# A change to a kernel

A Trainium2 kernel in raw Bass. Each change is traced through the code before it is run; then its result is given, and at the end why.

## The inputs

From the reference program:

~~~python
D_MODEL = 1024
BATCH = 1
SEQ = 1024
DEPTH = 1
GRID_W = 64
CTX_LEN = 256
EPS = 1e-6
ROPE_THETA = 10000.0
Q_BLOCK = 128
BRANCH_WIDTH = D_MODEL // 2
N_BRANCH = 3
DA_HEADS = 4
DA_V_DIM = BRANCH_WIDTH // DA_HEADS
DA_QK_DIM = DA_V_DIM // 2
POOL_WINDOWS = (2, 4, 8, 16)
POOL_GROUPS = 4
POOL_GROUP = BRANCH_WIDTH // POOL_GROUPS
WA_HEAD_DIM = 64
WA_HEADS = BRANCH_WIDTH // WA_HEAD_DIM
WA_KV_HEADS = 2
WA_GROUP = WA_HEADS // WA_KV_HEADS
WA_WINDOW = 128
WA_BLOCK = 128
D_FF = ((8 * D_MODEL + 3 * 256 - 1) // (3 * 256)) * 256
IN_SPLITS = (
    DA_HEADS * 2 * DA_QK_DIM,
    DA_HEADS * 2 * DA_QK_DIM,
    DA_HEADS * DA_V_DIM,
    BRANCH_WIDTH,
    WA_HEADS * WA_HEAD_DIM,
    WA_KV_HEADS * WA_HEAD_DIM,
    WA_KV_HEADS * WA_HEAD_DIM,
    N_BRANCH * D_MODEL,
)
kernel_name = 'hybrid_diffattn_pool_swa_adaln_block'
_drawn_inputs = setup_inputs
def setup_inputs(seed: int = 0) -> dict:
    key = jax.random.key(seed)
    ks = jax.random.split(key, 17)
    def nrm(k, shape, s):
        return jax.random.normal(k, shape, jnp.float32) * s
    return {
        'x': nrm(ks[0], (BATCH, SEQ, D_MODEL), 1.0),
        'c': nrm(ks[1], (BATCH, D_MODEL), 1.0),
        'ctx': nrm(ks[2], (BATCH, CTX_LEN, D_MODEL), 1.0),
        'c_ctx': nrm(ks[3], (D_MODEL,), 1.0),
        'w_ada': nrm(ks[4], (DEPTH, D_MODEL, 6 * D_MODEL), 0.5 * D_MODEL ** -0.5),
        'b_ada': nrm(ks[5], (DEPTH, 6 * D_MODEL), 0.02),
        'norm_g': 1.0 + nrm(ks[6], (DEPTH, 4, D_MODEL), 0.02),
        'w_in': nrm(ks[7], (DEPTH, D_MODEL, IN_WIDTH), D_MODEL ** -0.5),
        'da_lambda': nrm(ks[8], (DEPTH, 4, DA_QK_DIM), 0.1),
        'da_subln_g': 1.0 + nrm(ks[9], (DEPTH, DA_V_DIM), 0.02),
        'pool_w': nrm(ks[10], (DEPTH, POOL_GROUPS, POOL_GROUP, POOL_GROUP), POOL_GROUP ** -0.5),
        'pool_scale': 1.0 + nrm(ks[11], (DEPTH, BRANCH_WIDTH), 0.02),
        'wa_sink': nrm(ks[12], (DEPTH, WA_HEADS), 0.5),
        'w_branch': nrm(ks[13], (DEPTH, N_BRANCH, BRANCH_WIDTH, D_MODEL), BRANCH_WIDTH ** -0.5),
        'w_out': nrm(ks[14], (DEPTH, D_MODEL, D_MODEL), D_MODEL ** -0.5),
        'w_ffn_in': nrm(ks[15], (DEPTH, D_MODEL, 2 * D_FF), D_MODEL ** -0.5),
        'w_ffn_out': nrm(ks[16], (DEPTH, D_FF, D_MODEL), D_FF ** -0.5),
    }
def setup_inputs(seed=0):
    import zlib
    import numpy as np
    out = dict(_drawn_inputs(seed))
    spreads = {}
    factors = {'norm_g': 4.145, 'da_lambda': 5.024, 'da_subln_g': 8.0, 'pool_scale': 8.0, 'wa_sink': 8.0}
    for name, (base, spread) in spreads.items():
        noise = np.random.default_rng([zlib.crc32(name.encode()), seed]).standard_normal(out[name].shape)
        drawn = base * np.exp(spread * noise) if base else spread * noise
        out[name] = jnp.asarray(drawn.astype(out[name].dtype))
    for name, factor in factors.items():
        out[name] = (out[name] * factor).astype(out[name].dtype)
    return out
~~~

## The kernel

This version passes the check below. Parts that the changes do not touch are left out, as marked.

~~~python
import math
from contextlib import ExitStack
import numpy as np
import concourse.bass as bass
from concourse import mybir
F32 = mybir.dt.float32
F32R = mybir.dt.float32r
BF16 = mybir.dt.bfloat16
ALU = mybir.AluOpType
ACT = mybir.ActivationFunctionType
AX = mybir.AxisListType
P = 128
D = 1024
SEQ = 1024
# ... lines 15 to 19 left out
HALF = 512
NH = SEQ // HALF
GRID_W = 64
# ... lines 23 to 33 left out
D_FF = ((8 * D + 3 * 256 - 1) // (3 * 256)) * 256
FC = D_FF // P
# ... lines 36 to 46 left out
class Chain:
    def __init__(self, eng, sem, base=0):
        self.eng, self.sem, self.base, self.n = eng, sem, base, 0
# ... lines 50 to 52 left out
    def settle(self):
        self.eng.wait_ge(self.sem, self.base + self.n)
# ... lines 55 to 70 left out
def mixer_in(nc, sem, block, banks, io, keep):
# ... lines 72 to 76 left out
    UN = [(c, k) for c in range(3) for k in range(KC)]
    CH = [range(0, 4), range(4, 8), range(8, 10)]
    PAIRS = "ggrgrururgrgr" + "g" * 7
    NP = len(PAIRS)
    order = {kind: [p for p in range(NP) if PAIRS[p] == kind] for kind in "gru"}
    before = lambda kinds, p: sum(PAIRS[i] in kinds for i in range(p))
    assert [len(order[k]) for k in "gru"] == [12, 6, 2]
    with ExitStack() as ctx:
        sb = lambda n, s, d=F32: ctx.enter_context(nc.sbuf_tensor(n, s, d))
# ... lines 86 to 136 left out
        rows = spare[0:2, 512:1024].rearrange("p (a n) -> p a n", a=2)
# ... lines 138 to 140 left out
        small_in, x_in = sem("in_small"), {c: sem(f"in_x{c}") for c in (1, 2)}
# ... lines 142 to 161 left out
        table_in, rot_ready, rx_ready, rx_hi, rx_lo = (sem(f"pr_{n}") for n in ("table", "rot", "rx", "rx_hi", "rx_lo"))
# ... lines 163 to 186 left out
        def _(sp):
# ... lines 188 to 206 left out
            sp.dma_start(xt[1][:], xv[:, 4:8, :]).then_inc(x_in[1], 16)
            sp.wait_ge(turned, 8)
            sp.dma_start(xt[2][:, 0:2, :], cv).then_inc(x_in[2], 16)
# ... lines 210 to 255 left out
            for p in range(NP):
# ... lines 257 to 281 left out
                if PAIRS[p] != "r":
                    dst = io["gates"].rearrange("i m p n -> (i m) p n") if PAIRS[p] == "g" else io["u"]
                    first = 2 * before(PAIRS[p], p)
                    if PAIRS[p] == "g":
                        sp.wait_ge(sigmoids, 3 * before("g", p) + 2)
# ... lines 287 to 289 left out
                    if PAIRS[p] == "g":
                        sp.wait_ge(sigmoids, 3 * before("g", p) + 3)
# ... lines 292 to 389 left out
        def source(p, i):
            left, right = raw[p % 2]
# ... lines 392 to 394 left out
        def _(act):
            def statistics(c):
                a, b = CH[c][0], CH[c][-1] + 1
                if c:
                    act.wait_ge(x_in[c], 16)
# ... lines 400 to 540 left out
            def upper_left(p):
                act.wait_ge(acc_done, p * PRODUCTS + 4)
                if PAIRS[p] == "r":
                    act.wait_ge(rope_out[0], 32 * (before("r", p) + 1))
                    act.activation(xr[0][:, 0:HALF], banks[4 * (p % 2)], ACT.Copy).then_inc(c11, 1)
                else:
                    act.wait_ge(ost_out[0], 16 * before("gu", p))
# ... lines 548 to 598 left out
        def low_part(eng, u):
# ... lines 600 to 602 left out
            eng.wait_ge(hi_ready, u + 1)
            eng.tensor_tensor(h_lo[:, k, t0:t0 + w], src, h_hi[:, k, t0:t0 + w].bitcast(F32), ALU.subtract)\
               .then_inc(lo_ready[u % 2], 1)
        def moving_lo(eng, name, b, src, k):
            eng.wait_ge(cut_hi[name], k + 1)
            part = src[:, k, :].rearrange("p (a n) -> p a n", a=2) if b is T4 else src[:, k, :]
            eng.tensor_tensor(at_k(b, k)[1], part, at_k(b, k)[0].bitcast(F32), ALU.subtract).then_inc(cut_lo[name], 1)
# ... lines 610 to 651 left out
        def _(v):
            ch = Chain(v, dve)
            def copy_rows(k):
# ... lines 655 to 657 left out
                v.tensor_copy(rows[:, k % 2, :], row_bank(k)[0:2, 0:2 * P]).then_inc(row_ready, 1)
# ... lines 659 to 743 left out
            def s13(p):
                left, right = raw[p % 2]
# ... lines 746 to 748 left out
                v.tensor_tensor(s3[:], left[:, 0:KH], right[:, 0:KH], ALU.subtract).then_inc(s_ready, 1)
                v.wait_ge(s_ready, p * 4 + 1)
                v.tensor_tensor(right[:, 0:KH], right[:, 0:KH], right[:, KH:KC], ALU.add).then_inc(s_ready, 1)
            def s2(p):
                left, right = raw[p % 2]
                v.wait_ge(w_lo_ready, p * PRODUCTS + 1)
                v.wait_ge(s_ready, p * 4 + 2)
                v.tensor_tensor(left[:, 0:KH], right[:, 0:KH], left[:, 0:KH], ALU.subtract).then_inc(s_ready, 1)
            def s4(p):
                left, right = raw[p % 2]
                v.wait_ge(w_lo_ready, p * PRODUCTS + 4)
                v.wait_ge(s_ready, p * 4 + 3)
                v.tensor_tensor(left[:, KH:KC], left[:, KH:KC], left[:, 0:KH], ALU.subtract).then_inc(s_ready, 1)
# ... lines 762 to 794 left out
            def target(p, row, half):
                if PAIRS[p] == "r":
                    v.wait_ge(rope_out[row], 32 * (before("r", p) + 1 - row))
                    return xr[row][:, half * HALF:(half + 1) * HALF]
                v.wait_ge(ost_out[row], 16 * before("gu", p))
# ... lines 800 to 902 left out
def load_head(io, sp, h, buffers, landed):
    q, k, ks, val = buffers
    split = lambda tile, part: io["qk"][tile, part].rearrange("(s d) n -> d s n", d=HD)
    for part, a in ((0, 0), (1, HD)):
        sp.dma_start(q[a:a + HD].bitcast(F32), split(h, part)[:, :, 0:SEQ]).then_inc(landed, 16)
        sp.dma_start(k[a:a + HD].bitcast(F32), split(DA_HEADS + h, part)).then_inc(landed, 16)
        sp.dma_start(ks[a:a + HD].bitcast(F32), split(DA_HEADS + h, 1 - part)).then_inc(landed, 16)
    sp.dma_start(val, io["vals"][h].rearrange("t p n -> p t n")).then_inc(landed, 16)
# ... lines 911 to 913 left out
def load_window_qk(io, sp, kv, buffers, landed):
    qs, k_st, k_sw = buffers
    k = io["qk"][12]
    for dst, a, part in ((k_st, 0, 0), (k_st, HD, 1), (k_sw, 0, 1), (k_sw, HD, 0)):
        for d0, s0, w in ((0, SEQ, CTX), (CTX, 0, SEQ)):
            sp.dma_start(dst[a:a + HD, d0:d0 + w].bitcast(F32), k[part, kv * HD:(kv + 1) * HD, s0:s0 + w]).then_inc(landed, 16)
    for n in range(2):
        for part, a in ((0, 0), (1, HD)):
            src = io["qk"][8 + 2 * kv + n, part].rearrange("(s d) n -> d s n", d=HD)
            sp.dma_start(qs[n][a:a + HD, :, 0:SEQ].bitcast(F32), src[:, :, 0:SEQ]).then_inc(landed, 16)
def diff(nc, sem, block, banks, io, keep):
    psum, ident, neg_lam, o, ss = keep["psum"], keep["ident"], keep["neg_lam"], keep["o"], keep["o_ss"]
    TILES = DA_HEADS * TL
    LAG_TURN, LAG_AV = 2, 3
    COLS = [(0, HALF), (HALF, HALF), (2 * HALF, TOK - 2 * HALF)]
    with ExitStack() as ctx:
        sb = lambda n, s, d=F32: ctx.enter_context(nc.sbuf_tensor(n, s, d))
# ... lines 931 to 951 left out
        u_in, u_used, piece_used, pool_step = sem("da_u_in"), sem("da_u_used"), sem("da_piece_used"), sem("da_pool")
# ... lines 953 to 962 left out
        RING = ("last", "low", "high")
        KEYS = {"low": range(0, 4), "high": range(4, 8), "last": range(8, TT)}
        STEPS = TILES + LAG_AV
        def slot(i, what):
# ... lines 967 to 969 left out
        def _(sp):
# ... lines 971 to 983 left out
            for g in range(G):
# ... lines 985 to 989 left out
                sp.dma_start(upad[:, PAD:PAD + SEQ], io["u"][g]).then_inc(u_in, 16)
                sp.dma_start(inv[:], io["inv_count"][g:g + 1, :].to_broadcast([P, SEQ])).then_inc(u_in, 16)
# ... lines 992 to 996 left out
            for j in range(2):
                sp.dma_start(keep["stage"][j][:], io["late"][:, j * D:(j + 1) * D]).then_inc(stage_in, 16)
# ... lines 999 to 1012 left out
        def _(pool):
# ... lines 1014 to 1017 left out
            for g, w in enumerate(POOL_WINDOWS):
                pool.wait_ge(u_in, 32 * (g + 1))
# ... lines 1020 to 1024 left out
                other = win[i]
# ... lines 1026 to 1043 left out
        def _(pe):
# ... lines 1045 to 1071 left out
            def products(t, bank):
# ... lines 1073 to 1190 left out
def load_window_keys(io, sp, kv, dst, w, first, landed):
    k = io["qk"][12]
    for tile, a, part in ((dst[0], 0, 0), (dst[0], HD, 1), (dst[1], 0, 1), (dst[1], HD, 0)):
        sp.dma_start(tile[a:a + HD].bitcast(F32), k[part, kv * HD:(kv + 1) * HD, first:first + w]).then_inc(landed, 16)
def window(nc, sem, block, banks, io, keep):
# ... lines 1196 to 1198 left out
    UN = WA_KV * KU
# ... lines 1200 to 1205 left out
    with ExitStack() as ctx:
        sb = lambda n, s, d=F32: ctx.enter_context(nc.sbuf_tensor(n, s, d))
# ... lines 1208 to 1248 left out
        STEPS = UN + 3
# ... lines 1250 to 1269 left out
        def slot(what, u, part=0):
# ... lines 1271 to 1281 left out
        def _(sp):
            def load_v(kv, landed):
                v = io["vals"][DA_HEADS].rearrange("t p (g d) -> g p t d", g=WA_KV)[kv]
                sp.dma_start(val[kv][:, 2:TT, :], v[:, 0:TL, :]).then_inc(landed, 16)
                sp.dma_start(val[kv][:, 0:2, :], v[:, TL:TT, :]).then_inc(landed, 16)
# ... lines 1287 to 1315 left out
        def _(pe):
# ... lines 1317 to 1357 left out
            def products(u):
# ... lines 1359 to 1512 left out
        def _(pool):
            pool.wait_ge(*att["products"])
# ... lines 1515 to 1658 left out
def merge(nc, sem, block, banks, io, keep):
    y_hi, y_lo, m = keep["y_hi"], keep["y_lo"], keep["m"]
    psum, first, done = keep["psum"], keep["merge_first"], keep["branches"]
    with ExitStack() as ctx:
        sb = lambda n, s, d=F32: ctx.enter_context(nc.sbuf_tensor(n, s, d))
        w_raw, w_in = keep["b_raw"], keep["b_in"]
# ... lines 1665 to 1672 left out
        keep["merge"] = {"rows": (m_ready, KC), "early_rows": (m_ready, KC - 1), "products": (acc_done, 3 * KC),
# ... lines 1674 to 1676 left out
        def _(sp):
            for j in range(2):
                sp.dma_start(keep["stage"][j][:], io["w_out"][j * P:(j + 1) * P, :]).then_inc(keep["o_in"][j], 16)
            sp.wait_ge(*done["rows"])
            for j in range(2):
                sp.dma_start(g[j][:], gates[j]).then_inc(g_in[j], 16)
            for t in range(2, KC):
# ... lines 1684 to 1688 left out
                sp.dma_start(w_raw[j][:], io["w_br"][t]).then_inc(w_in[j], 16)
# ... lines 1690 to 1692 left out
        def _(pe):
            first["product"](pe, 2)
            for t in range(1, KC):
                pe.wait_ge(w_lo_ready, t)
                for a, i in enumerate(order(t)):
# ... lines 1698 to 1711 left out
        def _(act):
            act.wait_ge(*done["rows"])
            for t in range(1, KC):
                act.wait_ge(w_in[t % 2], 16 * (t // 2 + 1))
                if t >= 3:
                    act.wait_ge(acc_done, 3 * (t - 1))
                act.activation(w_hi[t % 2][:], w_raw[t % 2][:], ACT.Copy).then_inc(w_hi_ready, 1)
        @block.gpsimd
        def _(pool):
            for t in range(1, KC):
# ... lines 1722 to 1725 left out
                pool.tensor_tensor(w_lo[t % 2][:], w_raw[t % 2][:], w_hi[t % 2][:].bitcast(F32), ALU.subtract).then_inc(w_lo_ready, 1)
        @block.vector
        def _(v):
            ch = Chain(v, dve)
            for t in range(KC):
                out = m[:, t, :]
                v.wait_ge(g_in[t % 2], 16 * (t // 2 + 1))
                for a, i in enumerate(order(t)):
# ... lines 1734 to 1745 left out
def residual_ffn_in(nc, sem, block, banks, io, keep):
# ... lines 1747 to 1751 left out
    stage = keep["stage"]
    with ExitStack() as ctx:
        sb = lambda n, s, d=F32: ctx.enter_context(nc.sbuf_tensor(n, s, d))
        w_in = keep["o_in"] + [sem(f"rs_w_in{j}") for j in range(2, 6)]
        before, passed, m_first = keep["merge"], sem("rs_passed"), sem("rs_m_first")
# ... lines 1757 to 1766 left out
        w_raw = [w[:] for w in stage] + [keep["o_raw"][:, j, :] for j in range(4)]
        x_in, x_out = ([sem(f"rs_{n}{j}") for j in range(2)] for n in ("x_in", "x_out"))
# ... lines 1769 to 1772 left out
        chunk_done, part_hi, part_lo, t2_sum, t4_sum = (sem(f"rs_{n}") for n in ("chunk", "part_hi", "part_lo", "t2_sum", "t4_sum"))
# ... lines 1774 to 1779 left out
        raw = [[stage[j][:].rearrange("p (k c) -> p k c", c=P) for j in range(2)], [own_raw[:, j, :, :] for j in range(2)]]
# ... lines 1781 to 1800 left out
        t2b_lo_ready = sem("fi_t_lo_T2b")
        f_out = [sem(f"fi_f_out{j}") for j in range(2)]
        f_sums, fs_out = sem("fi_f_sums"), sem("fi_fs_out")
        f_sum = [h2[:, KH + n, 0:HALF] for n in range(4)]
        w_ff = io["w_ff"]
# ... lines 1806 to 1812 stand in the diff
            return slice((t - FH) * P, (t - FH + 1) * P)
        def second_half(t):
            return slice(t * P, (t + 1) * P)
        def turned_x(t, k):
            return banks[4 + 2 * (t % 2) + k // 4][:, (k % 4) * P:(k % 4 + 1) * P]
# ... lines 1818 to 1820 left out
        def sums(i):
            return {1: 2, 2: 1, 4: 3, 5: 4}.get(i)
        def pairs(eng, step, own=1):
            for p in range(1, own):
                step(p, p)
            with eng.Fori((own - 1) // 2, FC // 2 - 1) as it:
                for j in range(2):
                    step(it * 2 + (1 + j), 1 + j)
            step(FC - 1, FC - 1)
        @block.sync
        def _(sp):
            sp.wait_ge(*before["cleared"])
            sp.sem_inc(passed, 1)
            sp.wait_ge(*before["branch0"])
            for k in FIRST[2:]:
                if PLACE[k] < 2:
                    sp.wait_ge(w_lo_ready, PLACE[k] + 1)
                sp.dma_start(w_raw[PLACE[k]], io["w_out"][k * P:(k + 1) * P, :]).then_inc(w_in[PLACE[k]], 16)
            sp.wait_ge(*before["rows"])
            for t in range(2):
                sp.dma_start(x[t][:], io["x"][t * P:(t + 1) * P, :]).then_inc(x_in[t], 16)
# ... lines 1842 to 1844 left out
            for t in range(TL):
                if t >= 2:
                    sp.wait_ge(x_out[t % 2], 16 * (t // 2))
                    sp.wait_ge(xn_ready, t - 1)
                    sp.dma_start(x[t % 2][:], io["x"][t * P:(t + 1) * P, :]).then_inc(x_in[t % 2], 16)
# ... lines 1850 to 1869 left out
            def store_sums(j):
                sp.wait_ge(f_sums, j * 4 + 4)
                sp.dma_start(io["fs"][j], h2[:, KH:KC, 0:HALF]).then_inc(fs_out, 16)
            step(0, 0)
            with sp.Fori(0, FC // 2 - 2) as it:
                for j in range(2):
                    step(it * 2 + (1 + j), 1 + j)
                    if j == 0:
                        store_sums(it)
            step(FC - 3, FC - 3)
            store_sums(FC // 2 - 2)
# ... lines 1881 to 1890 stand in the diff
            keep["store_last_sums"] = lambda sp: store_sums(FC // 2 - 1)
        @block.tensor
        def _(pe):
            BANK = (0, 2, 3, 0, 1, 2, 3)
            ONTO = (3, 5, 6)
            def turn(t):
# ... lines 1897 to 1899 left out
                else:
                    pe.wait_ge(*before["banks"][2 + t])
# ... lines 1902 to 1911 left out
            pe.wait_ge(*before["cleared"])
            pe.sem_inc(passed, 1)
            for t in range(TL):
# ... lines 1915 to 1918 left out
                if t < 2:
                    pe.wait_ge(*before["banks"][t])
# ... lines 1921 to 1976 left out
            with pe.Fori(1, FC // 2 - 1) as it:
                for j in range(2):
                    step(it * 2 + (1 + j), 3 + j)
            step(FC - 1, FC - 1)
        @block.scalar
        def _(act):
# ... lines 1983 to 2034 left out
            act.wait_ge(*before["cleared"])
            act.sem_inc(passed, 1)
            act.wait_ge(*before["branch2"])
            for k in FIRST:
                if k == FIRST[2]:
                    act.wait_ge(*before["branch0"])
                    act.wait_ge(*before["early_rows"])
                    act.activation(m_hi[0][:, 0:KC - 1, :], m[:, 0:KC - 1, 0:P], ACT.Copy).then_inc(m_first, 1)
                if k == KC - 1:
                    act.wait_ge(*before["products"])
                act.wait_ge(w_in[PLACE[k]], 16 if k in FIRST[:6] else 32)
                act.activation(w_hi[:, k, :], w_raw[PLACE[k]], ACT.Copy).then_inc(w_hi_ready, 1)
            act.sem_inc(m_hi_ready, 1)
            act.wait_ge(*before["rows"])
# ... lines 2049 to 2100 left out
            def step(p, q):
                first_product(p, q)
                if q == FC - 1:
                    second_product(p, q)
                    act.wait_ge(*keep["ffn"]["three"])
                    early["act"](act, 0)
                    silu(p, q, 0)
                    early["act"](act, 1)
# ... lines 2109 to 2142 left out
        def _(pool):
# ... lines 2144 to 2163 left out
                pool.wait_ge(fw_hi_ready, p * PRODUCTS + i + 1)
                pool.tensor_tensor(f_lo[i], source(q, i), f_hi[i].bitcast(F32), ALU.subtract).then_inc(fw_lo_ready, 1)
            def t_part_lo(n, ks, at, hi, done):
                pool.wait_ge(t_hi_ready[n], hi)
                pool.tensor_tensor(t_lo[:, n, ks, at], src[n][:, ks, at], t_hi[:, n, ks, at].bitcast(F32), ALU.subtract)\
# ... lines 2169 to 2176 stand in the diff
            def weight_low(k):
                pool.wait_ge(w_hi_ready, chunk_at(k))
                pool.wait_ge(w_lo_ready, chunk_at(k) - 1)
                pool.tensor_tensor(w_lo[:, k, :], w_raw[PLACE[k]], w_hi[:, k, :].bitcast(F32), ALU.subtract).then_inc(w_lo_ready, 1)
            pool.sem_inc(passed, 1)
            pool.wait_ge(*before["tile6"])
# ... lines 2183 to 2187 left out
            pool.wait_ge(*before["early_rows"])
# ... lines 2189 to 2220 left out
        def _(v):
# ... lines 2222 to 2263 left out
            v.wait_ge(*before["cleared"])
# ... lines 2265 to 2268 left out
            for k in FIRST[4:]:
                v.wait_ge(w_hi_ready, chunk_at(k))
                v.wait_ge(w_lo_ready, chunk_at(k) - 1)
                v.tensor_tensor(w_lo[:, k, :], w_raw[PLACE[k]], w_hi[:, k, :].bitcast(F32), ALU.subtract).then_inc(w_lo_ready, 1)
            for t in range(TL):
# ... lines 2274 to 2283 left out
                v.wait_ge(x_in[t % 2], 16 * (t // 2 + 1))
# ... lines 2285 to 2356 left out
            def finish(p, q, ch):
                b, o = 4 * (q % 2), out[q % 2]
                v.wait_ge(u2_ready, p + 1)
                v.wait_ge(z_ready, p + 1)
                ch.did(v.tensor_tensor(z[:], u2, z[:], ALU.add))
                if q:
                    v.wait_ge(prod_done, p * PRODUCTS + 6)
                else:
                    v.wait_ge(prod0, prod0_at(5))
                v.tensor_tensor(fx[:], u2, banks[b + 2], ALU.add).then_inc(fx_ready, 1)
                if q >= 2:
                    v.wait_ge(f_out[q % 2], (p - q % 2) * 8)
                if q:
                    v.wait_ge(prod_done, p * PRODUCTS + 7)
                ch.did(v.tensor_tensor(o[:, 0, :], u2, banks[b + 3], ALU.add))
                ch.settle()
                for n, part in enumerate((o[:, 0, :], z[:])):
                    v.wait_ge(silu_ready, p * 2 + n + 1)
                    v.tensor_tensor(o[:, n, :], g[n][:], part, ALU.mult).then_inc(f_ready, 1)
            def even_sum(j, later=True):
                if later:
                    v.wait_ge(fs_out, j * 16)
# ... lines 2379 to 2385 left out
                v.wait_ge(f_sums, j * 4 + 3)
                v.tensor_tensor(f_sum[3], out[1][:, 0, :], f_sum[1], ALU.subtract).then_inc(f_sums, 1)
            def step(p, q, it=None):
                ch = Chain(v, fdve, p * 2)
# ... lines 2390 to 2399 stand in the diff
                s13(p + 1, q + 1)
                read_early(p, q)
                s2(p + 1, q + 1)
                shared(p, q)
                s4(p + 1, q + 1)
                finish(p, q, ch)
# ... lines 2406 to 2418 left out
            finish(0, 0, Chain(v, fdve, 0))
            even_sum(0, False)
            with v.Fori(0, FC // 2 - 1) as it:
                for j in range(2):
                    step(it * 2 + (1 + j), 1 + j, it)
# ... lines 2424 to 2441 stand in the diff
    b = {"slots": [overlay(nc, SLOT * j, f"u_slot{j}", [P, 4, HALF], F32R, "right") for j in range(4)]}
    with ExitStack() as ctx:
        sb = lambda n, s, d=F32: ctx.enter_context(nc.sbuf_tensor(n, s, d))
        first = sb("u_first", [P, KC, SEQ])
        b["slots"] += [sb(f"u_slot{j}", [P, 4, HALF], F32R) for j in range(4, RING)]
        b["x"] = [sb(f"u_x{t}", [P, D]) for t in range(T)]
# ... lines 2448 to 2457 stand in the diff
        i, j = divmod(s, PRODUCT_STEPS)
        sums = {P5: 0, P6: 1, P7: 2, P3: 3}
        if i in sums:
            return io["fs"][j, :, sums[i], :]
        chunk, half = {P1: (2 * j, 0), P2: (2 * j + 1, 0), P4: (2 * j + 1, 1)}[i]
# ... lines 2463 to 2479 stand in the diff
            if s == first_step:
                sp.wait_ge(*stored)
        sp.dma_start(keep["f_raw"][s % F_RAWS], f_source(s)).then_inc(keep["f_in"][s % F_RAWS], 16)
    def slot_free(eng, s):
        i, j = divmod(s, PRODUCT_STEPS)
        if j == PRODUCT_STEPS - 1:
            eng.wait_ge(b["acc_sem"], T * (i + 1))
        else:
            eng.wait_ge(b["acc_k_sem"], s + 1 - i)
    def act_cut(act, s):
        i, j = divmod(s, PRODUCT_STEPS)
        slot = b["slots"][s % RING]
# ... lines 2492 to 2507 stand in the diff
        v.tensor_tensor(slot[:, 1, :], w_source(s), slot[:, 0, :].bitcast(F32), ALU.subtract).then_inc(b["w_lo_sem"], 1)
    def dve_sum(v, s):
# ... lines 2510 to 2525 stand in the diff
    b, cuts, before = keep["ffn_out"], keep["ffn_out_cuts"], keep["ffn"]
    low, high, x, row, junk, ss = (b[n] for n in ("low", "high", "x", "row", "junk", "ss"))
    acc_k, acc_done = b["acc_k_sem"], b["acc_sem"]
    x_in, row_in = [sem(f"fo_x_in{t}") for t in range(T)], sem("fo_row_in")
    copied, joined = sem("fo_copied"), sem("fo_joined")
    sq_high, weighed, rest_ready = sem("fo_sq_high"), sem("fo_weighed"), sem("fo_rest")
    ss_ready, mean_ready, root_ready, y_ready, out_ready, stored, dve = (
        sem(f"fo_{n}") for n in ("ss", "mean", "root", "y", "out", "stored", "dve"))
    X, Y = banks[0:T], banks[T:2 * T]
    left, right = (lambda rows, t: rows[:, t, 0:HALF]), (lambda rows, t: rows[:, t, HALF:D])
# ... lines 2536 to 2547 stand in the diff
        for t in range(T):
            sp.wait_ge(out_ready, t + 1)
            sp.dma_start(row_of(t), low[:, t, :]).then_inc(stored, 16)
            sp.dma_start(x[t][:], io["x_mid"][T + t]).then_inc(x_in[t], 16)
        for t in range(T):
            sp.wait_ge(y_ready, T + t + 1)
            sp.dma_start(row_of(T + t), high[:, t, :]).then_inc(stored, 16)
        sp.wait_ge(stored, 16 * 2 * T)
    @block.tensor
    def _(pe):
        BANKS = {P1: X, P5: Y, P6: X, P3: Y, P2: Y, P7: X, P4: X}
        ONTO = (P6, P3, P7, P4)
        READ = {P6: (copied, T), P3: (copied, 2 * T), P7: (copied, 3 * T)}
        def tile(i, s, t):
            slot = b["slots"][s % RING]
            at = slice(t * P, (t + 1) * P)
            first, last = s % PRODUCT_STEPS == 0, (s + 1) % PRODUCT_STEPS == 0
            return parts_product(pe, BANKS[i][t], (slot[:, 2, at], slot[:, 3, at]), (slot[:, 0, :], slot[:, 1, :]),
                                 first and i not in ONTO, last, i in ONTO)
        def ready(s):
            pe.wait_ge(b["w_lo_sem"], s + 1)
            pe.wait_ge(b["f_lo_sem"], s + 1)
        def bank_read(i, t):
            if i == P1:
                pe.wait_ge(*before["others"])
            elif i == P5:
                for n in ("bank4", "bank5", "bank6", "bank7"):
                    pe.wait_ge(*before[n])
            elif i == P2:
# ... lines 2577 to 2581 left out
        for s in range(STEPS - AHEAD):
            i = s // PRODUCT_STEPS
            ready(s)
            for t in range(T):
                if s % PRODUCT_STEPS == 0:
                    bank_read(i, t)
                mm = tile(i, s, t)
                if s == end_of(i):
                    mm.then_inc(acc_done, 1)
            if s != end_of(i):
                mm.then_inc(acc_k, 1)
        for s in range(STEPS - AHEAD, STEPS):
            ready(s)
        for t in range(T):
            for s in range(STEPS - AHEAD, STEPS):
# ... lines 2597 to 2599 left out
    def _(act):
        def copies(i, bank, rows, part):
            act.wait_ge(acc_done, T * (i + 1))
            for t in range(T):
                act.activation(part(rows, t), bank[t], ACT.Copy).then_inc(copied, 1)
        def squares(n, rows, ready, count, done):
            for t in range(T):
# ... lines 2607 to 2609 left out
                act.activation(junk[:, 0:n], rows(t), ACT.Square, accum_out=ss[:, (8 if n < D else 0) + t:(9 if n < D else 1) + t])\
                   .then_inc(done, 1)
        for s in range(2, STEPS):
            if s == 4:
                act.wait_ge(*before["products"])
            cuts["act"](act, s)
            if s == end_of(P1) + RING:
                copies(P1, X, low, left)
            if s == end_of(P5) + RING:
                copies(P5, Y, high, right)
            if s == end_of(P6) + RING:
                copies(P6, X, low, right)
            if s == end_of(P2) + RING + 1:
                squares(D, lambda t: low[:, t, :], joined, T, ss_ready)
            if s == end_of(P2) + RING + 3:
                act.wait_ge(mean_ready, 1)
                act.activation(ss[:, 0:T], ss[:, 0:T], ACT.Sqrt).then_inc(root_ready, 1)
            if s == end_of(P7) + RING:
                squares(HALF, lambda t: right(high, t), joined, 2 * T, sq_high)
# ... lines 2629 to 2631 left out
            act.wait_ge(acc_done, 6 * T + t + 1)
            act.wait_ge(ss_ready, n)
            act.activation(junk[:, 0:HALF], X[t], ACT.Square, accum_out=ss[:, n:n + 1]).then_inc(ss_ready, 1)
            act.wait_ge(mean_ready, t + 2)
            act.activation(ss[:, n:n + 1], ss[:, n:n + 1], ACT.Sqrt).then_inc(root_ready, 1)
# ... lines 2637 to 2648 stand in the diff
        def join(i, bank, rows, part):
            v.wait_ge(copied, 3 * T)
            for t in range(T):
                v.wait_ge(acc_done, T * i + t + 1)
                v.tensor_tensor(part(rows, t), bank[t], part(rows, t), ALU.add).then_inc(joined, 1)
# ... lines 2654 to 2666 stand in the diff
                v.wait_ge(ss_ready, T)
                v.tensor_scalar(ss[:, 0:T], ss[:, 0:T], 1.0 / D, EPS, ALU.mult, ALU.add).then_inc(mean_ready, 1)
            if s == end_of(P2) + RING + 4:
# ... lines 2670 to 2677 stand in the diff
                v.wait_ge(sq_high, T)
                v.tensor_scalar(ss[:, 8:12], ss[:, 8:12], 1.0 / D, EPS, ALU.mult, ALU.add).then_inc(rest_ready, 1)
        for t in range(T):
            v.tensor_tensor(right(high, t), right(high, t), row[:, HALF:D], ALU.mult).then_inc(weighed, 1)
        v.wait_ge(rest_ready, 1)
        for t in range(T):
# ... lines 2684 to 2687 left out
            v.tensor_tensor(left(high, t), X[t], row[:, 0:HALF], ALU.mult).then_inc(weighed, 1)
# ... lines 2689 to 2691 left out
            v.wait_ge(x_in[t], 32)
            v.scalar_tensor_tensor(out=high[:, t, :], in0=high[:, t, :], scalar=one, in1=x[t][:], op0=ALU.mult, op1=ALU.add)\
             .then_inc(y_ready, 1)
def tables():
    f = np.float32
    rows = SEQ // GRID_W
    row = np.repeat(np.arange(rows, dtype=f), GRID_W)
    col = np.tile(np.arange(GRID_W, dtype=f), rows)
# ... lines 2700 to 2714 left out
def lay_out(x, c, ctx, c_ctx, w_ada, b_ada, norm_g, w_in, da_lambda, da_subln_g, pool_w, pool_scale, wa_sink,
            w_branch, w_out, w_ffn_in, w_ffn_out):
    a = lambda v: np.ascontiguousarray(v)
    w = np.asarray(w_in)[0]
# ... lines 2719 to 2728 left out
    w_ff = a(np.asarray(w_ffn_in)[0].reshape(KC, P, 2, FC, P).transpose(3, 2, 1, 0, 4))
    cT = a(np.stack([np.asarray(c)[0], np.asarray(c_ctx)]).reshape(2, KC, P).transpose(2, 0, 1))
    return {
# ... lines 2732 to 2737 left out
        "w_br": w_br, "w_out": a(np.asarray(w_out)[0]), "w_ff": w_ff, "w_ffn_out": a(np.asarray(w_ffn_out)[0]),
    }
SCRATCH = {"qk": [13, 2, P, TOK], "u": [BC, P, SEQ], "late": [P, 2 * D], "vals": [DA_HEADS + 1, TT, P, P],
           "gates": [3, KC, P, SEQ], "f": [FC, P, SEQ], "fs": [FC // 2, P, 4, HALF], "x_mid": [TL, P, D], "late_row": [1, D]}
def program(nc, io, upto=99):
    with ExitStack() as ctx:
        lasting = lambda name: ctx.enter_context(nc.semaphore(name))
        taken = []
        def sem(name):
            taken.append(nc.alloc_semaphore(name=name))
            return taken[-1]
        tensor = lambda stack, n, s, d=F32, side="left": stack.enter_context(nc.sbuf_tensor(n, s, d, side=side))
        psum = ctx.enter_context(nc.psum_tensor("psum", [P, 8 * HALF], F32))
        banks = [psum[:, i * HALF:(i + 1) * HALF] for i in range(8)]
        keep = {"psum": psum, "silu_x": tensor(ctx, "silu_x", [P, KC]), "ident": tensor(ctx, "ident", [P, P]),
                "neg_lam": tensor(ctx, "neg_lam", [P, 1]), "sub_g": tensor(ctx, "sub_g_sb", [P, 1]),
                "gate_row": tensor(ctx, "gate_row", [P, D]),
                "A2": tensor(ctx, "A2", [P, KC]), "B2": tensor(ctx, "B2", [P, KC])}
        attention = ctx.enter_context(ExitStack())
        ROOM = 2 * SEQ + 4 * TOK + TT * P
        keep["room"] = overlay(nc, 0, "room", [P, ROOM], F32, "right")
        keep["pw"] = [overlay(nc, skip, n, [P, 4, P], F32R, "right") for skip, n in ((0, "pool_w_hi"), (4 * P, "pool_w_lo"))]
        keep["wa_kc1"] = overlay(nc, ROOM, "wa_kc1", [P, 2, CTX], F32R, "right")
        keep["wa_val1"] = overlay(nc, ROOM + 2 * CTX, "wa_val1", [P, TT, HD], F32, "right")
        keep["wa_pw"] = overlay(nc, ROOM + 2 * CTX + TT * HD, "wa_pw", [P, 4, P], F32, "right")
        keep["w0_parts"] = [overlay(nc, skip, f"b_{n}_first", [P, 3, BC, P], F32R, "right") for skip, n in ((0, "hi"), (3 * BC * P, "lo"))]
        keep["m"] = overlay(nc, 0, "m", [P, KC, SEQ], F32, "right")
        keep["head0"] = [tensor(attention, n, shape, d, "right")[:] for n, shape, d in
# ... lines 2766 to 2775 left out
        live = [keep["products"][0], keep["last_gate"][0]] + [out[0] for out in keep["gates_out"]] + \
               [keep["last_reads"][n] for n in ("c11", "u2", "c12", "c21", "c22")]
        keep["past"] = [s for s in taken if all(s is not other for other in live)]
        taken[:] = [s for s in taken if all(s is not other for other in keep["past"])]
        keep["stage"] = [tensor(ctx, f"stage{j}", [P, D]) for j in range(2)]
        keep["late_rows"] = tensor(attention, "late_rows", [P, 2 * D], F32, "right")
        keep["o"] = tensor(attention, "o", [P, DA_HEADS * TL, P], F32, "right")
        keep["o_ss"] = tensor(attention, "o_squares", [P, DA_HEADS * TL], F32, "right")
        keep["wa_const"] = {n: tensor(attention, f"wa_{n}", [P, w], d, "right") for n, w, d in
# ... lines 2785 to 2799 left out
        if True:
            keep["b_raw"] = [tensor(ys, f"b_raw{j}", [P, 3, BC, P]) for j in range(2)]
            for j, part in enumerate(("hi", "lo")):
                if j == 0:
                    keep["rows"] = overlay(nc, 0, "rows", [P, 4, D])
                    keep["early"] = overlay(nc, 4 * D, "early", [P, 2 * D])
# ... lines 2806 to 2811 left out
            merge_sems = [s for s in taken if all(s is not other for other in past)]
            window(nc, sem, block, banks, io, keep)
            keep["past_branches"] = [s for s in taken if all(s is not other for other in merge_sems)]
# ... lines 2815 to 2821 left out
            with ExitStack() as h2:
# ... lines 2823 to 2830 left out
                keep["f_in"] = [sem(f"fo_f_in{j}") for j in range(F_RAWS)]
                residual_ffn_in(nc, sem, block, banks, io, keep)
        ffn_out(nc, sem, block, banks, io, keep)
# ... lines 2834 to 2840 left out
    io = {k: nc.dram_tensor(f"in_{k}", a.shape, mybir.dt.from_np(a.dtype), kind="ExternalInput").ap()
          for k, a in laid.items()}
    for k, shape in SCRATCH.items():
        io[k] = nc.dram_tensor(f"{k}_dram", shape, F32, kind="Internal").ap()
# ... lines 2845 to 2848 left out
~~~

## The check

Each version is built for the chip and then run in the instruction-level simulator with its race detector on. The run must end, and the outputs must be finite and agree with the reference within bounds. A version can fail by a data race, a semaphore race, a deadlock, NaN or inf, wrong values, a read of memory that it has not written, or a refusal by the build. The simulator fills memory that was never written with NaN and refuses most reads of bytes that still belong to an earlier tile.

## Change 1, to the kernel above

~~~diff
--- before.py
+++ after.py
@@ -1806,7 +1806,7 @@
         keep["ffn"] = {"products": (prod_done, FC * PRODUCTS), "three": (prod_done, FC * PRODUCTS - 4),
                        "bank4": (silu_ready, 2 * FC - 1), "bank5": (u2_ready, FC), "bank6": (fx_ready, FC), "bank7": (f_ready, 2 * FC + 3),
                        "others": (f_ready, 2 * FC + 2), "stored": [(f_out[j], 16 * FC // 2) for j in range(2)] + [(fs_out, 16 * FC // 2)]}
-        keep["f_stored"] = ((PRODUCT_STEPS - 1, keep["ffn"]["stored"][0]), (PRODUCT_STEPS, keep["ffn"]["stored"][2]),
+        keep["f_stored"] = ((PRODUCT_STEPS - 1, keep["ffn"]["stored"][0]), (PRODUCT_STEPS, (fs_out, 16 * (FC // 2 - 1))), (2 * PRODUCT_STEPS - 1, keep["ffn"]["stored"][2]),
                             (P2 * PRODUCT_STEPS, keep["ffn"]["stored"][1]))
         early = keep["ffn_out_cuts"]
         def first_half(t):
@@ -1881,10 +1881,10 @@
             for p in (FC - 2, FC - 1):
                 if p == FC - 2:
                     sp.wait_ge(fw_lo_ready, (FC - 1) * PRODUCTS)
-                    for s in range(3):
+                    for s in range(F_RAWS):
                         early["sp"](sp, s)
                 if p == FC - 1:
-                    for s in range(3, 5):
+                    for s in range(F_RAWS, F_RAWS + 2):
                         early["sp"](sp, s)
                 sp.wait_ge(f_ready, p * 2 + 6)
                 sp.dma_start(io["f"][p].rearrange("p (h n) -> p h n", h=NH), out[p % 2]).then_inc(f_out[p % 2], 16)
@@ -2169,8 +2169,8 @@
                     .then_inc(done, 1)
             def step(p, q):
                 if q == FC - 1:
-                    early["pool"](pool, 0)
-                    early["pool"](pool, 1)
+                    early["f"](pool, 0)
+                    early["f"](pool, 1)
                     return
                 for i in range(PRODUCTS):
                     weight_lo(p + 1, q + 1, i)
@@ -2390,10 +2390,8 @@
                 if q == FC - 1:
                     read_early(p, q)
                     early["dve"](v, 0)
-                    early["sum"](v, 0)
                     shared(p, q)
                     early["dve"](v, 1)
-                    early["sum"](v, 1)
                     finish(p, q, ch)
                     keep["last_sums"] = lambda: odd_sums(FC // 2 - 1)
                     return
@@ -2424,18 +2422,20 @@
             step(FC - 1, FC - 1)
 PRODUCT_STEPS = FC // 2
 STEPS = 7 * PRODUCT_STEPS
-RING, F_RAWS, W_RAWS = 6, 4, 6
+RING, F_RAWS, W_RAWS, SECONDS = 6, 4, 6, 4
 P1, P5, P6, P3, P2, P7, P4 = range(7)
-W_LOADS = {P1: (("even", 0), ("even", 1)), P5: (("odd", 1),), P3: (("odd", 1), ("even", 1)), P2: (("odd", 0),)}
+W_MAIN = {P1: ("even", 0), P5: ("odd", 1), P3: ("odd", 1), P2: ("odd", 0)}
+W_SECOND = {P1: ("even", 1), P3: ("even", 1)}
 SUMMED = (P1, P5, P3, P2)
 SUMS_OF = {P5: P1, P6: P5, P7: P3, P4: P2}
-def loads_until(s):
+SUM_LAG = 2
+def load_of(table, s):
     i, j = divmod(s, PRODUCT_STEPS)
-    return sum(len(W_LOADS.get(n, ())) for n in range(i)) * PRODUCT_STEPS + j * len(W_LOADS.get(i, ()))
+    return sum(n in table for n in range(i)) * PRODUCT_STEPS + j
+def step_of(table, n):
+    return sorted(table)[n // PRODUCT_STEPS] * PRODUCT_STEPS + n % PRODUCT_STEPS
 def sums_until(s):
     return sum(n // PRODUCT_STEPS in SUMMED for n in range(s + 1))
-def step_of_load(n):
-    return next(s for s in range(STEPS) if loads_until(s) <= n < loads_until(s + 1))
 def ffn_out_buffers(nc, sem, io, keep):
     SLOT, FIRST = 4 * HALF, KH
     T = TL // 2
@@ -2448,10 +2448,11 @@
         b["row"] = sb("late_row", [P, D])
         b["high"], b["low"] = sb("u_high", [P, T, D]), sb("u_low", [P, T, D])
         rest, other = sb("u_chain", [P, PRODUCT_STEPS - FIRST, HALF]), sb("u_other", [P, PRODUCT_STEPS, HALF])
+        seconds = [sb(f"u_second{n}", [P, HALF])[:] for n in range(SECONDS)]
         b["junk"], b["ss"] = sb("u_junk", [P, D], BF16), sb("u_ss", [P, 12])
     for n in ("w_hi", "w_lo", "f_hi", "f_lo", "acc_k", "acc", "w_sum"):
         b[n + "_sem"] = sem(f"fo_{n}")
-    stage, w_in = keep["stage"], keep["u_in"]
+    stage, w_in, second_in = keep["stage"], keep["u_in"], [sem(f"fo_second{n}") for n in range(SECONDS)]
     w_raw = [stage[n % 2][:, (n // 2) * HALF:(n // 2 + 1) * HALF] for n in range(4)] + [first[:, KH + 2 + n, HALF:SEQ] for n in range(2)]
     chain = [first[:, j, 0:HALF] if j < FIRST else rest[:, j - FIRST, :] for j in range(PRODUCT_STEPS)]
     def f_source(s):
@@ -2463,17 +2464,28 @@
         return io["f"][chunk, :, half * HALF:(half + 1) * HALF]
     def w_source(s):
         i, j = divmod(s, PRODUCT_STEPS)
-        return other[:, j, :] if i == P7 else chain[j] if i in SUMS_OF else w_raw[loads_until(s) % W_RAWS]
-    def landed(eng, n):
+        return other[:, j, :] if i == P7 else chain[j] if i in SUMS_OF else w_raw[load_of(W_MAIN, s) % W_RAWS]
+    def landed(eng, s):
+        n = load_of(W_MAIN, s)
         eng.wait_ge(w_in[n % W_RAWS], 16 * (n // W_RAWS + 1))
+    def rows_of(s, what):
+        rows, half = what
+        chunk = 2 * (s % PRODUCT_STEPS) + (rows == "odd")
+        return io["w_ffn_out"][chunk * P:(chunk + 1) * P, half * HALF:(half + 1) * HALF]
+    def sp_second(sp, s):
+        if s // PRODUCT_STEPS not in W_SECOND:
+            return
+        n = load_of(W_SECOND, s)
+        if n >= SECONDS:
+            sp.wait_ge(b["w_sum_sem"], sums_until(step_of(W_SECOND, n - SECONDS)))
+        sp.dma_start(seconds[n % SECONDS], rows_of(s, W_SECOND[s // PRODUCT_STEPS])).then_inc(second_in[n % SECONDS], 16)
     def sp_load(sp, s):
         i, j = divmod(s, PRODUCT_STEPS)
-        for a, (rows, half) in enumerate(W_LOADS.get(i, ())):
-            n, chunk = loads_until(s) + a, 2 * j + (rows == "odd")
+        if i in W_MAIN:
+            n = load_of(W_MAIN, s)
             if n >= W_RAWS:
-                sp.wait_ge(b["w_sum_sem"], sums_until(step_of_load(n - W_RAWS)))
-            sp.dma_start(w_raw[n % W_RAWS], io["w_ffn_out"][chunk * P:(chunk + 1) * P, half * HALF:(half + 1) * HALF])\
-              .then_inc(w_in[n % W_RAWS], 16)
+                sp.wait_ge(b["w_sum_sem"], sums_until(step_of(W_MAIN, n - W_RAWS)))
+            sp.dma_start(w_raw[n % W_RAWS], rows_of(s, W_MAIN[i])).then_inc(w_in[n % W_RAWS], 16)
         if s >= F_RAWS:
             sp.wait_ge(b["f_lo_sem"], s - F_RAWS + 1)
         for first_step, stored in keep["f_stored"]:
@@ -2492,16 +2504,16 @@
         if i in SUMS_OF:
             act.wait_ge(b["w_sum_sem"], sums_until(SUMS_OF[i] * PRODUCT_STEPS + j))
         else:
-            landed(act, loads_until(s))
+            landed(act, s)
         if s >= RING:
             slot_free(act, s - RING)
         act.activation(slot[:, 0, :], w_source(s), ACT.Copy).then_inc(b["w_hi_sem"], 1)
         act.wait_ge(keep["f_in"][s % F_RAWS], 16 * (s // F_RAWS + 1))
         act.activation(slot[:, 2, :], keep["f_raw"][s % F_RAWS], ACT.Copy).then_inc(b["f_hi_sem"], 1)
-    def pool_cut(pool, s):
+    def f_cut(eng, s):
         slot = b["slots"][s % RING]
-        pool.wait_ge(b["f_hi_sem"], s + 1)
-        pool.tensor_tensor(slot[:, 3, :], keep["f_raw"][s % F_RAWS], slot[:, 2, :].bitcast(F32), ALU.subtract).then_inc(b["f_lo_sem"], 1)
+        eng.wait_ge(b["f_hi_sem"], s + 1)
+        eng.tensor_tensor(slot[:, 3, :], keep["f_raw"][s % F_RAWS], slot[:, 2, :].bitcast(F32), ALU.subtract).then_inc(b["f_lo_sem"], 1)
     def dve_cut(v, s):
         slot = b["slots"][s % RING]
         v.wait_ge(b["w_hi_sem"], s + 1)
@@ -2510,16 +2522,18 @@
         i, j = divmod(s, PRODUCT_STEPS)
         if i not in SUMMED:
             return
-        n = loads_until(s)
-        raws = [w_raw[(n + a) % W_RAWS] for a in range(len(W_LOADS[i]))]
-        for a in range(len(raws)):
-            landed(v, n + a)
+        landed(v, s)
+        main, second = w_raw[load_of(W_MAIN, s) % W_RAWS], None
+        if i in W_SECOND:
+            n = load_of(W_SECOND, s)
+            v.wait_ge(second_in[n % SECONDS], 16 * (n // SECONDS + 1))
+            second = seconds[n % SECONDS]
         if i in (P1, P5):
             v.wait_ge(b["w_lo_sem"], s + 1)
-        out, left, right = {P1: lambda: (chain[j], raws[1], raws[0]), P5: lambda: (chain[j], raws[0], chain[j]),
-                            P3: lambda: (other[:, j, :], raws[0], raws[1]), P2: lambda: (chain[j], raws[0], chain[j])}[i]()
+        out, left, right = {P1: (chain[j], second, main), P5: (chain[j], main, chain[j]),
+                            P3: (other[:, j, :], main, second), P2: (chain[j], main, chain[j])}[i]
         v.tensor_tensor(out, left, right, ALU.subtract).then_inc(b["w_sum_sem"], 1)
-    keep["ffn_out"], keep["ffn_out_cuts"] = b, {"sp": sp_load, "act": act_cut, "pool": pool_cut, "dve": dve_cut, "sum": dve_sum}
+    keep["ffn_out"], keep["ffn_out_cuts"] = b, {"sp": sp_load, "act": act_cut, "f": f_cut, "dve": dve_cut, "sum": dve_sum, "second": sp_second}
 def ffn_out(nc, sem, block, banks, io, keep):
     T, AHEAD = TL // 2, 4
     end_of = lambda i: (i + 1) * PRODUCT_STEPS - 1
@@ -2536,12 +2550,15 @@
     row_of = lambda n: io["out"][n * P:(n + 1) * P, :]
     @block.sync
     def _(sp):
-        for s in range(5, STEPS):
+        sp.wait_ge(*before["products"])
+        for s in range(SECONDS):
+            cuts["second"](sp, s)
+        for s in range(6, STEPS):
+            cuts["second"](sp, s - SUM_LAG)
             cuts["sp"](sp, s)
-            if s == 8:
+            if s == 14:
                 keep["store_last_sums"](sp)
             if s == 3 * PRODUCT_STEPS:
-                sp.wait_ge(*before["products"])
                 for t in range(T):
                     sp.dma_start(x[t][:], io["x_mid"][t]).then_inc(x_in[t], 16)
                 sp.dma_start(row[:], io["late_row"].to_broadcast([P, D])).then_inc(row_in, 16)
@@ -2637,12 +2654,7 @@
     @block.gpsimd
     def _(pool):
         for s in range(2, STEPS):
-            cuts["pool"](pool, s)
-            t = s - (end_of(P2) + RING + 6)
-            if 0 <= t < T:
-                pool.wait_ge(y_ready, t + 1)
-                pool.wait_ge(x_in[t], 16)
-                nc.gpsimd.tensor_tensor(low[:, t, :], low[:, t, :], x[t][:], ALU.add).then_inc(out_ready, 1)
+            cuts["f"](pool, s)
     @block.vector
     def _(v):
         ch = Chain(v, dve)
@@ -2654,13 +2666,19 @@
         def lower(t):
             v.scalar_tensor_tensor(out=low[:, t, :], in0=low[:, t, :], scalar=ss[:, t:t + 1], in1=row[:], op0=ALU.mult, op1=ALU.mult)\
              .then_inc(y_ready, 1)
+        def lower_out(t):
+            v.wait_ge(y_ready, t + 1)
+            v.wait_ge(x_in[t], 16)
+            v.tensor_tensor(low[:, t, :], low[:, t, :], x[t][:], ALU.add).then_inc(out_ready, 1)
+        LOWER = {5: (lower, 0), 6: (lower_out, 0), 7: (lower, 1), 8: (lower_out, 1), 9: (lower, 2), 11: (lower_out, 2),
+                 12: (lower, 3), 13: (lower_out, 3)}
         for s in range(2, STEPS):
             cuts["dve"](v, s)
-            cuts["sum"](v, s)
-            if s == 6:
-                keep["last_sums"]()
             if s == end_of(P3) + RING - 1:
                 join(P3, Y, low, right)
+            cuts["sum"](v, s - SUM_LAG)
+            if s == 10:
+                keep["last_sums"]()
             if s == end_of(P2) + RING:
                 join(P2, Y, low, left)
             if s == end_of(P2) + RING + 2:
@@ -2670,8 +2688,9 @@
                 v.wait_ge(row_in, 16)
                 v.wait_ge(root_ready, 1)
                 ch.link(v.reciprocal(ss[:, 0:T], ss[:, 0:T]))
-            if 0 <= s - (end_of(P2) + RING + 5) < 4:
-                lower(s - (end_of(P2) + RING + 5))
+            if s - end_of(P2) - RING in LOWER:
+                finish, t = LOWER[s - end_of(P2) - RING]
+                finish(t)
             if s == end_of(P7) + RING - 1:
                 join(P7, X, high, right)
             if s == end_of(P7) + RING + 2:
~~~

### Trace

1. Hunks in order.
- `f_stored`: the gate at step 11 now asks `(fs_out, 16 * (FC // 2 - 1))`; the full `fs_out` count moves to step `2 * PRODUCT_STEPS - 1`.
- SP tail: early loads become 0..3 at `p == FC - 2` and 4, 5 at `p == FC - 1`.
- Pool: `early["pool"]` becomes `early["f"]`.
- DVE: both `early["sum"]` calls go.
- Tables: `W_MAIN`, `W_SECOND`, `load_of`, `step_of`, `SUM_LAG = 2`, `SECONDS = 4`.
- Buffers: four `u_second` tiles of [P, 512] F32 and four semaphores `fo_second`.
- `w_source`, `landed`, `sp_second`, `sp_load`, `act_cut`, `f_cut` and `dve_sum` are rewritten.
- SP in `ffn_out`: waits for `products`, loads seconds, starts at 6, stores the last sums at 14.
- Pool loses the final add; DVE gains `lower_out` and `LOWER`, lags the sums by 2, runs `last_sums` at 10.

2. Constants. D_FF = (8959 // 768) * 256 = 2816, FC = 22, PRODUCT_STEPS = 11, STEPS = 77. End steps: P1 10, P5 21, P6 32, P3 43, P2 54, P7 65, P4 76.

3. Do the tables index correctly? `load_of(W_MAIN, s)` gives 0..10 for P1, 11..21 for P5, 22..32 for P3 (keys 0 and 1 precede 3) and 33..43 for P2. `step_of(W_MAIN, 22)` is `sorted(table)[2] * 11` = 33. W_SECOND gives 0..10 for P1 and 11..21 for P3; `step_of(W_SECOND, 11)` = 33. They are inverses. `sp_second` returns before indexing for other steps, and `sp_load` and `act_cut` guard by table membership.

4. Are the operands the same matrices? P1: old `raws[1] - raws[0]` = even1 - even0, new `second - main`, the same. P3: old odd1 - even1, new `main, second`, the same. P5 and P2 subtract `chain[j]` from main, as before. The eager dict mentions `second` as None only in unselected entries. The values hold.

5. SP tail. Could loads 4 and 5 hang? Load 4 waits `f_lo_sem >= 1`, load 5 `>= 2`. The second increment is Pool's `early["f"](pool, 1)`, after ACT's `early["act"](act, 1)`, which follows `silu(p, q, 0)`. ACT needs `w_in[1]` and `f_in[1]`, both issued by SP at p = 20. DVE's `finish(21)` wants `f_out[1] >= 160`, ten odd stores, all issued earlier. Nothing printed on that path waits for store 21. The body of `silu` is left out, but its result is needed by `finish(21)` either way. No cycle shows.

6. Are the f chunks in DRAM before these loads? Loads 0..5 read chunks 0..10. SP has passed the f_ready wait for p = 19, which follows `finish(18)` with `f_out[0] >= 144`, chunks up to 16. Load 9 reads chunk 18 after SP passed `f_ready` 48, hence after `finish(20)`'s wait for 160. Load 10 waits for `f_out[0]` in full. Ordered.

7. Load 3 now lands in `f_raw[3]` before SP's wait for `f_ready` 46. Where `f_raw` is allocated is left out, so any alias with a tile of ffn-in is not decidable here. `w_raw[0..3]` are the stage halves; p = 20's weights in `stage` are released by `fw_lo_ready >= 21 * PRODUCTS`. `w_raw[4]` and `[5]` are now loaded later than before.

8. Gates on fs. At SP step 11 the wait is `fs_out >= 160`; ten stores (j 0..9) have been issued, the eleventh only at step 14, so no other increment can meet it. P5 reads `fs[j]` for j = 0..9 at steps 11..20. At 21 it reads `fs[10]`, gated on 176. Store 10 was issued at 14, so that wait ends.

9. Steady SP loop at s = 8: `sp_second(6)` waits sum of step 2, done in DVE iteration 4; load 8 waits sum 2 and `f_lo >= 5`, Pool step 4. DVE iteration 4 needs ACT 4 and loads up to 4. First trip s = 6: `sp_second(4)` waits sum 0, DVE iteration 2, whose second tile was issued before the loop. At s = 39: `sp_second(37)`, n = 15, waits `sums_until(33)` = 23, produced in DVE iteration 35. Load 39 is n = 28 and waits sum 33 too. At s = 14: load 14 waits sum 8, DVE iteration 10; the store waits for `last_sums`, also iteration 10. DVE iteration 10 needs loads up to 10. Every demand is at least four iterations behind.

10. Reuse of `w_raw`: the gate is the sum, which follows DVE's cut of the same step, itself behind `w_hi_sem`. VectorE is a strict FIFO, and the P1/P5 sums wait for `w_lo_sem`. Those two also overwrite `chain[j]` only after its cuts; P5's `act_cut(11 + j)` waits for sum j. P2's sum at iteration 46 + j overwrites `chain[j]` long after P6's cut at 22 + j. A second tile is reused only after its reading sum incremented.

11. Does delaying `last_sums` to iteration 10 expose `out[1]`? ACT's first copies into `low` come after `act_cut(16)`, which needs `f_in` of load 16. SP issues that after blocking on `f_sums` at 14, hence after `last_sums`. DVE itself now writes `chain[7]` and `chain[8]` before `last_sums`; whether those bytes alias `out` depends on left-out allocations.

12. The seconds tiles. They are temporary allocations whose bytes belong to ffn-in tiles. SP has passed `f_ready` 48 and then `prod_done`, so PE reads and the final g, z and fx reads are over. `out` and `f_sum` remain live, for their stores and `last_sums`. The location of `out` is not printed.

13. Space. The `ffn_out` left stack: first 32768, slots 16384, x 16384, row 4096, high and low 32768, rest 14336, other 22528, seconds 8192, junk 2048, ss 48: 149552 bytes. Lasting tiles printed: 4712 and stage 8192. Four right slots: 32768. With f_raw at 8192 the total is 203416 against about 212992. It fits by 9 KiB on what is printed. Four more semaphores against the 256 on the core, of which some are reserved, cannot be counted.

14. The moved add. DVE: iteration 64 reciprocal, 65 `lower(0)`, 66 `lower_out(0)` waiting `y_ready >= 1` and `x_in[0] >= 16`, ..., 72 `lower(3)`, 73 `lower_out(3)`. All precede 76. x was loaded at SP step 33; SP overwrites `x[t]` only after `out_ready`. The y_ready wait covers the same-engine read after write that the DRAIN does not, per the Trainium skill's VectorE page. SBUF operands are legal.

15. `join(P3)` at iteration 48 waits for products through step 43, whose parts exist, and `copied` 12 from ACT iteration 38. ACT at 61 and 63 and DVE at 60, 62 and 64 keep their order. SP's `products` wait, moved before the loop, depends on no later SP work.

16. Weighing. Counts, values and waits all close. The riskiest access is the DMA into `u_second` over ffn-in bytes, covered by `sp.wait_ge(*before["products"])` after SP's `f_ready` wait, except for a possible alias with `out` or `f_sum`. A race there is the leading alternative; a space or semaphore refusal is next. The forecast is a pass.

Verdict before the run: it passes the check (chance of passing: 75 in 100).

### Result

The version passed the check. It also gave the right result on a Trainium2 chip.

## Why change 1 passed

A near version deadlocked:

~~~text
DeadlockException: Deadlock detected!
simulate(): machine quiescent with 19 timeline(s) still parked — deadlock:
  core 0 I-14842: parked on SemWait { wait: SyncWait { sync_type: semaphore, id: 159, ant_name: Some("fi_fs_out"), wait_mode: sem_ge_imm, wait_value: Some(176), wait_reg: None }, receive_overhead_ns: 0 }
  core 0 I-15254: parked on SemWait { wait: SyncWait { sync_type: semaphore, id: 191, ant_name: Some("fo_f_lo"), wait_mode: sem_ge_imm, wait_value: Some(12), wait_reg: None }, receive_overhead_ns: 12 }
[cut]
~~~

From that version to this one:

~~~diff
--- before.py
+++ after.py
@@ -1807,5 +1807,5 @@
                        "bank4": (silu_ready, 2 * FC - 1), "bank5": (u2_ready, FC), "bank6": (fx_ready, FC), "bank7": (f_ready, 2 * FC + 3),
                        "others": (f_ready, 2 * FC + 2), "stored": [(f_out[j], 16 * FC // 2) for j in range(2)] + [(fs_out, 16 * FC // 2)]}
-        keep["f_stored"] = ((PRODUCT_STEPS - 1, keep["ffn"]["stored"][0]), (PRODUCT_STEPS, keep["ffn"]["stored"][2]),
+        keep["f_stored"] = ((PRODUCT_STEPS - 1, keep["ffn"]["stored"][0]), (PRODUCT_STEPS, (fs_out, 16 * (FC // 2 - 1))), (2 * PRODUCT_STEPS - 1, keep["ffn"]["stored"][2]),
                             (P2 * PRODUCT_STEPS, keep["ffn"]["stored"][1]))
         early = keep["ffn_out_cuts"]
~~~

The easiest place to break was the reload gate on `fs`. This change moves `keep["store_last_sums"](sp)` from `s == 8` to `s == 14`, on the same SP queue that runs `sp_load`. Before the store at `s == 14` only ten sum stores exist: `store_sums(it)` for 0 to 8 and `store_sums(FC // 2 - 2)`, so `fs_out` reaches 160 at most.

The near version kept `(PRODUCT_STEPS, keep["ffn"]["stored"][2])`, a wait for 176 at step 11. SP would have had to pass it to reach the store that supplies the last 16. The message shows that: `fi_fs_out` waits for 176. The wait on `fo_f_lo` for 12 is likely PE's `ready(11)`: step 11's f load was never issued, so no twelfth cut came.

The passing version asks `(fs_out, 16 * (FC // 2 - 1))` = 160 at step 11. P5 reads `fs[j]` for j 0 to 9 at steps 11 to 20. Step 21 reads `fs[10]`, and `2 * PRODUCT_STEPS - 1` = 21 carries the full 176, after the store at 14. In the original kernel the full wait at 11 was safe because the store came at 8.

The deciding rule is read from the code: a wait placed ahead of its only remaining supplier on one in-order queue never ends. The message confirms it.

The trace in hindsight. The forecast was right. Step 8 decided it: ten stores, 160 at step 11, the eleventh store at 14, 176 at step 21. Step 9 closes the other reload waits.



Step 5 left the body of `silu` unread. Steps 7, 11 and 12 left the place of `f_raw` and `out` open, and step 13 could not count the semaphores. The pass settles those for the checker: no alias race, no hang and no refusal appeared. The right result on the chip agrees, though one run does not prove the absence of a race. Step 8 did not spell out that keeping 176 at step 11 would hang; the near run shows it.

To carry over. When a store is moved later on a queue that also waits for its completion, recount how many stores precede each such wait, and check that the wait asks for no more than that while still covering every chunk read behind it.
